# A change to a kernel

A Trainium2 kernel in raw Bass. Each change is traced through the code before it is run; then its result is given, and at the end why.

## The inputs

From the reference program:

~~~python
D_MODEL = 2048
BATCH = 1
SEQ = 256
DEPTH = 1
N_BRANCH = 4
BRANCH_W = 1024
POOL_W = BRANCH_W
POOL_WINDOWS = (2, 4, 8, 16)
POOL_GROUPS = len(POOL_WINDOWS)
POOL_GW = POOL_W // POOL_GROUPS
SGU_W = BRANCH_W
SGU_HEADS = 8
SGU_HD = SGU_W // SGU_HEADS
CHUNK = 128
N_Q_HEADS = 16
N_KV_HEADS = 2
Q_PER_KV = N_Q_HEADS // N_KV_HEADS
HEAD_DIM = 64
ATTN_W = N_Q_HEADS * HEAD_DIM
KV_W = N_KV_HEADS * HEAD_DIM
WINDOW = 128
BLOCK = 128
NUM_BUCKETS = 32
MAX_DISTANCE = 128
CONV_W = BRANCH_W
CONV_K = 31
ALPHA = (2 * DEPTH) ** 0.25
BETA = (8 * DEPTH) ** -0.25
LN_EPS = 1e-5
IN_SPLITS = (POOL_W, POOL_W,
             SGU_W, SGU_W, SGU_W,
             ATTN_W, KV_W, KV_W, ATTN_W,
             2 * CONV_W, CONV_W,
             N_BRANCH * D_MODEL)
D_IN = sum(IN_SPLITS)
SPLIT_POINTS = [int(p) for p in np.cumsum(IN_SPLITS)[:-1]]
MEM_LEN = 256
EPS = 1e-6
NEG = -1e30
BIG = 1e30
NSA_HEADS = 8
NSA_KV_HEADS = 2
NSA_GROUP = NSA_HEADS // NSA_KV_HEADS
NSA_DK = 128
def setup_inputs(seed=0):
    out = dict(first_inputs(seed))
    for name, value in second_inputs(seed + 1).items():
        if name != "x":
            out[name + "_2"] = value
    return out
def setup_inputs(seed=0):
    import zlib
    import numpy as np
    out = dict(_drawn_inputs(seed))
    spreads = {}
    factors = {'pool_scale': 5.426,
     'sgu_ln_g': 8.0,
     'sgu_ln_b': 8.0,
     'sgu_b': 4.556,
     'attn_sinks': 8.0,
     'rel_bias': 4.983,
     'conv_b': 8.0,
     'conv_ln_g': 6.306,
     'conv_ln_b': 6.868,
     'g_q_2': 3.012,
     'g_kc_2': 7.906,
     'g_ks_2': 5.666,
     'g_kw_2': 5.455,
     'b_gk_2': 3.682,
     'g_gla_out_2': 3.175,
     'g_cross_2': 8.0,
     'g_mem_2': 8.0,
     'g_cq_2': 8.0,
     'g_ck_2': 8.0,
     'g_ffn_2': 8.0}
    for name, (base, spread) in spreads.items():
        noise = np.random.default_rng([zlib.crc32(name.encode()), seed]).standard_normal(out[name].shape)
        drawn = base * np.exp(spread * noise) if base else spread * noise
        out[name] = jnp.asarray(drawn.astype(out[name].dtype))
    for name, factor in factors.items():
        out[name] = (out[name] * factor).astype(out[name].dtype)
    return out
~~~

## The kernel

This version passes the check below. Parts that the changes do not touch are left out, as marked.

~~~python
import math
from contextlib import ExitStack
import concourse.bass as bass
import numpy as np
from concourse import mybir
F32 = mybir.dt.float32
F32R = mybir.dt.float32r
ALU = mybir.AluOpType
ACT = mybir.ActivationFunctionType
AX = mybir.AxisListType.X
P = 128
NT = 2
D = 2048
KB = 1024
NR = 5
NH = 4
ALPHA = 2.0 ** 0.25
LN_EPS = 1e-5
RMS_EPS = 1e-6
BRANCH = 1024
NEG = -1e30
AHEAD = 4.0
COLS = [range(0, 4), range(4, 9), range(9, 16)]
SLOPES = [2.0 ** -(h + 1) for h in range(8)]
def offsets(sizes):
    at, out = 0, {}
    for name, n in sizes:
        out[name] = (at, at + n)
        at += n
    return out, at
PP, PP_N = offsets([("conv_w", 248), ("conv_b", 8), ("sgu_b", 8), ("g_mix", 16), ("g_mem", 16), ("g_cross", 16),
                    ("g_ffn", 16), ("pool_scale", 8), ("g_q", 1), ("g_kc", 1), ("g_ks", 1), ("g_kw", 1), ("g_cq", 1),
                    ("g_ck", 1), ("g_nsa", 1), ("g_gla", 2), ("pe_k", 32), ("pe_v", 32), ("sinks", 16),
                    ("b_gate", 24)])
CC, CC_N = offsets([("ident", 128), ("upper", 256), ("sel", 144), ("diag", 128), ("anyvis", 2), ("cmp", 240),
                    ("dist", 256), ("fold", 30)])
S1 = dict(kv=(6144, 6400), q0=(5120, 5632), q1=(5632, 6144), cg0=(6400, 6912), cg1=(6912, 7424),
          dg0=(8448, 8960), dv0=(7424, 7936), dg1=(8960, 9472), dv1=(7936, 8448), dd0=(9472, 9984),
          dd1=(9984, 10496), v0=(3072, 3584), v1=(3584, 4096), u0=(2048, 2560), u1=(2560, 3072),
          bg0=(4096, 4608), bg1=(4608, 5120), a0=(0, 512), a1=(512, 1024), ag0=(1024, 1536), ag1=(1536, 2048))
for _i in range(4):
    for _n in range(4):
        S1[f"g{_i}{_n}"] = (10496 + _i * D + _n * 512, 10496 + _i * D + _n * 512 + 512)
S2 = dict(ql=(2584, 3096), kl=(3096, 3608), vl0=(3608, 4120), vl1=(4120, 4632), rl0=(4648, 5160), rl1=(5160, 5672),
          q0=(0, 512), q1=(512, 1024), kcvc=(1024, 1536), ksvs=(1536, 2048), kwvw=(2048, 2560))
class Count:
    def __init__(self, sem):
        self.sem, self.value, self.when = sem, 0, {}
def due(tok):
    if tok is None:
        return 0.0
    if isinstance(tok, list):
        return max([due(x) for x in tok] + [0.0])
    return tok[0].when.get(tok[1], 0.0)
def elements(pattern):
    n = 1
    for _, size in pattern.ap[1:]:
        n *= size
    return n
def estimate(made, kind):
    done = made.ins
    n = max([elements(done.outs[0])] + [elements(x) for x in done.ins[:1]])
    if kind == "dve":
        return 0.16 + n / 960
    if kind == "act":
        return 0.2 + n / 1200
    n = elements(done.outs[0])
    if done.is_transpose:
        return 0.109
    kind = done.ins[0].dtype
    if kind == F32R:
        return (n + 32) / 2400 if n > 96 else 0.213
    if kind == F32:
        return 2 * max(0.11, n / 1200)
    return 0.107 + n / 2400
class Lane:
    def __init__(self, engine, sem, kind):
        self.engine, self.count, self.waited = engine, Count(sem), {}
        self.now, self.kind = 0.0, kind
    def wait(self, *tokens):
        for tok in tokens:
            if tok is None:
                continue
            if isinstance(tok, list):
                self.wait(*tok)
                continue
            count, value = tok
            self.now = max(self.now, due(tok) + 0.1)
            if self.waited.get(count, 0) < value:
                self.waited[count] = value
                self.engine.wait_ge(count.sem, value)
    def do(self, fn, *tokens):
        self.wait(*tokens)
        self.count.value += 1
        made = fn(self.engine)
        self.now += estimate(made, self.kind)
        self.count.when[self.count.value] = self.now
        made.then_inc(self.count.sem, 1)
        return (self.count, self.count.value)
    def then(self, fn, *tokens):
        return self.do(fn, self.last(), *tokens)
    def silent(self, fn):
        self.now += estimate(fn(self.engine), self.kind)
    def last(self):
        return (self.count, self.count.value)
    def dma(self, out, in_, count, *tokens):
        self.wait(*tokens)
        count.value += 16
        self.engine.dma_start(out, in_).then_inc(count.sem, 16)
        return (count, count.value)
def build(nc, dr, out):
    ctx = ExitStack()
    with ctx:
        body(nc, dr, out, ctx)
def body(nc, dr, out, ctx):
    def sem(name):
        return ctx.enter_context(nc.semaphore(name))
# ... lines 118 to 121 left out
    def region(name, kib):
        where[name] = cursor[0]
        cursor[0] += int(kib * KB)
# ... lines 125 to 145 left out
    region("st", 0.875)
    assert cursor[0] <= end, (cursor[0], end)
    names = [0]
    def at(reg, shape, dt=F32, off=0, name=None):
        names[0] += 1
        return nc.alloc_sbuf_tensor_at(name or f"t{names[0]}_{reg}", [P] + list(shape), dt, offset=where[reg] + int(off))
    raw = at("raw", [NR, 1024])
    whi = at("whi", [NH, 1024], F32R)
    wlo = at("wlo", [NH, 1024], F32R)
    pp = at("pp", [PP_N])
    cc = at("cc", [CC_N])
    def par(name, a=0, b=None):
        lo, hi = PP[name]
        return pp[:, lo + a:(hi if b is None else lo + b)]
    def con(name, a=0, b=None):
        lo, hi = CC[name]
        return cc[:, lo + a:(hi if b is None else lo + b)]
    ident = con("ident")
    banks = [ctx.enter_context(nc.psum_tensor(f"ps{i}", [P, 512], F32)) for i in range(8)]
    V = Lane(nc.vector, sem("s_dve"), "dve")
    S = Lane(nc.scalar, sem("s_act"), "act")
    T = Lane(nc.tensor, sem("s_pe"), "pe")
    SP = Lane(nc.sync, sem("s_sp"), "sp")
    def ready(*toks):
        while max([due(x) for x in toks]) > T.now - 0.6:
            yield
    raw_landed = [Count(sem(f"s_raw{i}")) for i in range(NR)]
    n_loads = [0]
    def load(dst, src, *tokens):
        n_loads[0] += 1
        return SP.dma(dst, src, Count(sem(f"s_load{n_loads[0]}")), *tokens)
    bg_free = {b: None for b in (4, 5, 6, 7)}
    flags = {}
# ... lines 179 to 181 left out
        def __init__(self, pool, ring):
            self.pool, self.turn, self.tok = pool, 0, None
            self.lo, self.n, self.at = ring[0], ring[1], 0
        def start(self):
            self.tok = [V.last(), S.last(), T.last()]
        def bank(self):
            b = self.pool[self.turn % len(self.pool)]
            self.turn += 1
            T.wait(bg_free[b])
            return b
        def freed(self):
            return bg_free[self.pool[self.turn % len(self.pool)]]
        def stat(self, n):
            if self.at + n > self.n:
                self.at = 0
            a = self.lo + self.at
            self.at += n
            return st[:, a:a + n]
        def v(self, *fns, after=None, n=None):
            V.wait(self.tok, after)
            for fn in fns:
                tok = V.do(fn)
            self.tok = tok
            return tok
        def s(self, *fns, after=None, n=None):
            S.wait(self.tok, after)
            for fn in fns:
                tok = S.do(fn)
            self.tok = tok
            return tok
        def pe(self, fns, after=None):
            T.wait(self.tok, after)
            for fn in fns[:-1]:
                T.silent(fn)
            self.tok = T.do(fns[-1])
            return self.tok
    class Operand:
        def __init__(self, reg, kts, off=0):
            self.hi = at(reg, [kts, 256], F32R, off)
            self.lo = at(reg, [kts, 256], F32R, off + kts * 1024)
            self.ready = [None] * kts
    def split_into(op, kt, n, src, tok, scale=1.0, scales=None, behind=None):
        if scales is None:
            a = S.do(lambda e: e.activation(op.hi[:, kt:kt + n, :], src, ACT.Copy, scale=scale), tok, behind)
            b = V.do(lambda e: e.scalar_tensor_tensor(out=op.lo[:, kt:kt + n, :], in0=src, scalar=scale,
                                                      in1=op.hi[:, kt:kt + n, :].bitcast(F32), op0=ALU.mult,
                                                      op1=ALU.subtract), a, behind)
        else:
            for k in range(n):
                sc = scales(kt + k)
# ... lines 232 to 241 left out
    def turn_start(c, kt, src, tok):
        b = c.bank()
        ps = banks[b][:].rearrange("p (k n) -> p k n", k=2)
        T.wait(tok)
        for k in range(2):
            for t in range(NT):
                fn = lambda e, k=k, t=t: e.transpose(ps[:, k, t * P:(t + 1) * P], src(t, kt + k), ident)
                if k == 1 and t == 1:
                    got = T.do(fn)
                else:
                    T.silent(fn)
        return b, ps, got
    def turn_seq(c, op, kts, src, tok, scale=1.0, scales=None, behind=None):
        def finish():
            k0, b, ps, got = pend.pop()
            c.tok = bg_free[b] = split_into(op, k0, 2, ps, got, scale, scales, behind)
# ... lines 258 to 267 left out
    units, chunks = [], []
    def unit(name, w, n, kts, op, use, rows=None, need=(), k0=0, flip=False):
        u = dict(name=name, w=w, n=n, kts=kts, op=op, use=use, rows=rows, index=len(units),
                 need=need, k0=k0, flip=flip)
        per = w.shape[2]
        assert kts % per == 0 and per * n <= 1024, (name, kts, per, n)
        for c in range(kts // per):
            chunks.append((u, c, per))
        units.append(u)
# ... lines 277 to 281 left out
    def pump(most=10 ** 6):
        while sent[0] < min(most, len(chunks)) and (sent[0] < NR or sent[0] - NR in raw_free):
            d = sent[0]
            u, c, per = chunks[d]
            n = per * u["n"]
            tok = SP.dma(raw[:, d % NR, 0:n], u["w"][c].rearrange("p k n -> p (k n)"), raw_landed[d % NR],
                         raw_free.get(d - NR))
            ch_split[d] = ("raw", tok)
            sent[0] += 1
    hl = {"n": 0, "pe": {}}
    hl_slot = {}
    def split_chunk(d):
        u, c, per = chunks[d]
        tok = ch_split[d][1]
        if u["rows"] is not None:
            return
        n = per * u["n"]
        k = hl["n"]
        hl["n"] += 1
        hl_slot[d] = k
        free = hl["pe"].get(k - NH)
        s = k % NH
        a = S.do(lambda e: e.activation(whi[:, s, 0:n], raw[:, d % NR, 0:n], ACT.Copy), tok, free)
# ... lines 305 to 309 left out
    def pe_chunk(d):
# ... lines 311 to 313 left out
        first, last = c == 0, (c + 1) * per == u["kts"]
        if u["rows"] is not None:
            if first:
                T.wait(slot_free[i][0], slot_free[i][1])
            w = raw[:, d % NR, 0:per * n].rearrange("p (k n) -> p k n", n=n)
            for k in range(per):
# ... lines 320 to 322 left out
                if k == per - 1:
                    tok = T.do(fn)
                else:
                    T.silent(fn)
            raw_free[d] = tok
# ... lines 328 to 336 left out
            T.wait(op.ready[u["k0"] + c * per + k])
        toks = []
        if u["flip"]:
            T.wait(slot_free[i][0], slot_free[i][1])
            for k in range(per):
                at_ = slice(k * n, k * n + P)
                for j, (w, x) in enumerate(((whi, op.hi), (whi, op.lo), (wlo, op.hi))):
                    fn = lambda e, x=x, w=w, k=k, j=j, at_=at_: e.matmul(
                        banks[2 * i][:, 0:256], w[:, s, at_], x[:, k, :], start=(k == 0 and j == 0),
                        stop=(k == per - 1 and j == 2))
                    if k == per - 1 and j == 2:
                        tok = T.do(fn)
                    else:
                        T.silent(fn)
            step()
            hl["pe"][hl_slot[d]] = tok
            slot_free[i] = [u["use"](0, banks[2 * i], tok)] * 2
            flags[u["name"]] = True
            return
        for t in range(NT):
            if first:
                T.wait(slot_free[i][t])
            bk = banks[2 * i + t]
            for k in range(per):
                kt = c * per + k
                for j, (x, w) in enumerate(((op.hi, h), (op.lo, h), (op.hi, l))):
                    fn = lambda e, x=x, w=w, kt=kt, k=k, t=t, j=j, bk=bk: e.matmul(
                        bk[:, 0:n], x[:, u["k0"] + kt, t * P:(t + 1) * P], w[:, k, :],
                        start=(kt == 0 and j == 0), stop=(kt == u["kts"] - 1 and j == 2))
                    if k == per - 1 and j == 2:
                        toks.append(T.do(fn))
                    else:
                        T.silent(fn)
            if t == 0:
                step()
        hl["pe"][hl_slot[d]] = toks[1]
        if last:
            for t in range(NT):
                slot_free[i][t] = u["use"](t, banks[2 * i + t], toks[t])
            flags[u["name"]] = True
    def inverse_rms(c, x, scratch, r, r3, width, after=None):
        n = int(np.prod(x.shape[1:]))
        c.v(lambda e: e.tensor_tensor(scratch, x, x, ALU.mult), after=after, n=n)
        c.v(lambda e: e.tensor_reduce(r3, scratch, AX, ALU.add), n=n)
        c.v(lambda e: e.tensor_scalar(r, r, 1.0 / width, RMS_EPS, ALU.mult, ALU.add), n=8)
        c.s(lambda e: e.activation(r, r, ACT.Sqrt), n=1800)
        return c.v(lambda e: e.reciprocal(r, r), n=8)
    def norm(c, x, scratch, after=None, extra=None):
        rows, lead, width = x.shape[0], list(x.shape[1:-1]), x.shape[-1]
        n = int(np.prod(lead))
        r = c.stat(n)[0:rows, :]
        r3 = r if len(lead) == 1 else r.rearrange("p (a b) -> p a b", a=lead[0])
        inverse_rms(c, x, scratch, r, r3, width, after)
        c.v(lambda e: e.tensor_tensor(x, x, r3.unsqueeze(len(lead) + 1).to_broadcast([rows] + lead + [width]),
                                      ALU.mult), n=n * width)
        return c.tok
    def root(c, r, eps):
        c.v(lambda e: e.tensor_scalar(r, r, eps, None, ALU.add), n=8)
        c.s(lambda e: e.activation(r, r, ACT.Sqrt), n=1800)
        return c.v(lambda e: e.reciprocal(r, r), n=8)
    def turn_start_in_place(c, buf, col, tok):
        b = c.bank()
        T.wait(tok)
        for k in range(2):
            for t in range(NT):
                fn = lambda e, k=k, t=t: e.transpose(banks[b][:, k * 256 + t * P:k * 256 + (t + 1) * P],
                                                     buf[:, t, col + k * P:col + (k + 1) * P], ident)
                got = T.do(fn) if (k and t) else T.silent(fn)
        return b, got
    def turn_in_place(c, jobs):
        def finish():
            (buf, col, tok, scale, *other), b, got = pend.pop()
            dst = other[0] if other else buf[:, :, col:col + 256]
            src = banks[b][:].rearrange("p (k n) -> p k n", k=2)
            if scale is None:
                fn = lambda e: e.activation(dst, src, ACT.Copy)
            else:
                fn = lambda e: e.activation(dst, src, ACT.Copy, scale=scale)
            c.tok = bg_free[b] = S.do(fn, got)
        pend = []
        for job in jobs:
            if len(c.pool) == 1 and pend:
                finish()
            yield from ready(job[2], *[bg_free[b] for b in c.pool if len(c.pool) == 1])
            pend.insert(0, (job,) + turn_start_in_place(c, job[0], job[1], job[2]))
            if len(pend) > 1:
                finish()
            yield
        finish()
    def attend(c, nh, nk, scores, bias, L, PT, values, emit, factor=None, sinks=None, gate=(),
               rows=None):
        yield from ready(c.tok, c.freed())
        b = c.bank()
        c.pe([lambda e, h=h: e.matmul(banks[b][:, h * nk:(h + 1) * nk], scores(h)[0], scores(h)[1], start=True,
                                      stop=True) for h in range(nh)])
        yield
        L3 = L[:, 0:nh * nk].rearrange("p (h k) -> p h k", h=nh)
        src = banks[b][:, 0:nh * nk].rearrange("p (h k) -> p h k", h=nh)
        if bias is not None:
            bg_free[b] = c.v(*bias(src, L3))
            src = L3
        mx, nm, sm = c.stat(nh), c.stat(nh), c.stat(nh)
        c.v(lambda e: e.tensor_reduce(mx, src, AX, ALU.max), n=nh * nk)
        if sinks is not None:
            ex = c.stat(nh)
            c.v(lambda e: e.tensor_tensor(mx, mx, sinks, ALU.max), n=8)
            c.v(lambda e: e.tensor_tensor(ex, sinks, mx, ALU.subtract),
                lambda e: e.tensor_scalar(nm, mx, -1.0, None, ALU.mult), n=8)
        elif rows is not None:
            c.v(lambda e: e.scalar_tensor_tensor(out=nm, in0=mx, scalar=-1.0, in1=rows[0], op0=ALU.mult,
                                                 op1=ALU.mult), after=rows[1])
        else:
            c.v(lambda e: e.tensor_scalar(nm, mx, -1.0, None, ALU.mult), n=8)
        fns = [lambda e, h=h: e.activation(L3[:, h, :], src[:, h, :], ACT.Exp, bias=nm[:, h:h + 1],
                                           scale=rows[0][:, h:h + 1] if rows else 1.0,
                                           accum_out=sm[:, h:h + 1]) for h in range(nh)]
        if sinks is not None:
# ... lines 454 to 465 left out
        if sinks is not None:
            r = V.do(lambda e: e.tensor_tensor(sm, sm, ex, ALU.add), r)
        r = V.do(lambda e: e.reciprocal(sm, sm), r)
        if factor is not None:
            r = V.do(lambda e: e.tensor_tensor(sm, sm, factor, ALU.mult), r)
# ... lines 471 to 475 left out
        b = c.bank()
        w = values(0, 0).shape[-1]
        nkt = nk // P
        c.pe([lambda e, h=h, k=k: e.matmul(banks[b][:, h * w:(h + 1) * w], PT[:, (h * nkt + k) * P:(h * nkt + k + 1) * P],
# ... lines 480 to 507 left out
    py = at("H0", [NT, 1024])
# ... lines 509 to 511 left out
    G = at("W", [NT, 512])
    yc, yd = Operand("Y0a", 8), Operand("Y1a", 8)
    yb, ya = Operand("Y0a", 8), Operand("Y1a", 8)
    X = at("H0", [NT, D])
    mop = Operand("A", 16)
    def in1(name, use, need=()):
        lo, hi = S1[name]
        unit(name, dr["w_in"][name], hi - lo, 16, xop, use, need=need)
    def keep(dst, name, free=None):
        def use(t, ps, tok):
            d = dst(t)
            last_use[name] = S.do(lambda e: e.activation(d, ps[:, 0:d.shape[-1]], ACT.Copy), tok,
                                  last_use[free] if free else last_use["x_split"])
            return last_use[name]
        return use
    def keep_silu(dst, name, free=None):
        def use(t, ps, tok):
            d = dst(t)
            a = S.do(lambda e: e.activation(d, ps[:], ACT.Tanh, scale=0.5), tok,
                     last_use[free] if free else last_use["x_split"])
            last_use[name] = V.do(lambda e: e.scalar_tensor_tensor(out=d, in0=d, scalar=1.0, in1=ps[:], op0=ALU.add,
                                                                   op1=ALU.mult), a)
            return last_use[name]
        return use
    def halves_of(buf):
        return [lambda t, i=i: buf[:, t, i * 512:(i + 1) * 512] for i in range(2)]
# ... lines 538 to 542 left out
    def use_dg(i):
        def use(t, ps, tok):
            d = glu[:, t, i * 512:(i + 1) * 512]
            last_use[f"dg{i}{t}"] = S.do(lambda e: e.activation(d, ps[:], ACT.Tanh, scale=0.5), tok)
            return last_use[f"dg{i}{t}"]
        return use
    def use_dv(i):
        def use(t, ps, tok):
            d = glu[:, t, i * 512:(i + 1) * 512]
            r = V.do(lambda e: e.scalar_tensor_tensor(out=d, in0=d, scalar=1.0, in1=ps[:], op0=ALU.add,
                                                      op1=ALU.mult), tok, last_use[f"dg{i}{t}"])
            last_use[f"dv{i}"] = r
            return r
        return use
# ... lines 557 to 559 left out
    def branch_units(i, op, first):
        for n in range(4):
            def use_g(t, ps, tok):
                last_use[f"G{t}"] = S.do(lambda e: e.activation(G[:, t, :], ps[:], ACT.Tanh, scale=0.5), tok,
                                         last_use.get(f"G{t}"))
                return last_use[f"G{t}"]
            def use_b(t, ps, tok, n=n):
                m = merged[:, t, n * 512:(n + 1) * 512]
                d = m if first else G[:, t, :]
                r = V.do(lambda e: e.scalar_tensor_tensor(out=d, in0=G[:, t, :], scalar=1.0, in1=ps[:], op0=ALU.add,
                                                          op1=ALU.mult), tok, last_use[f"G{t}"])
                last_use[f"G{t}"] = r
                if not first:
                    last_use[f"G{t}"] = V.do(lambda e: e.tensor_tensor(m, m, G[:, t, :], ALU.add), r,
                                             last_use[f"m{n}"])
                last_use[f"m{n}"] = last_use[f"G{t}"]
                return r
# ... lines 577 to 588 left out
    for i, d in enumerate(halves_of(pa)):
        in1(f"a{i}", keep(d, f"a{i}", "conv"))
    for i, d in enumerate(halves_of(pg)):
        in1(f"ag{i}", keep_silu(d, f"ag{i}", "conv"))
    branch_units(1, yb, False)
    branch_units(0, ya, False)
    def use_out(n):
        def use(t, ps, tok):
            d = X[:, t, n * 512:(n + 1) * 512]
            r = V.do(lambda e: e.scalar_tensor_tensor(out=d, in0=d, scalar=ALPHA, in1=ps[:], op0=ALU.mult,
                                                      op1=ALU.add), tok, last_use["x"])
            last_use["wo"] = r
            return r
        return use
# ... lines 603 to 605 left out
    def until(*names_):
        while not all(flags.get(x) for x in names_):
            yield
    def bias_table():
# ... lines 610 to 649 left out
    def attention_part(c, parity):
        yield from until("attn_start", "B1")
        c.tok = last_use["attn_start"]
        L, PT = LP1[:, 2 * parity, :], LP1[:, 2 * parity + 1, :]
        p0 = 64 * parity
        for t in range(NT):
            nk = P * (t + 1)
            nh = 512 // nk
            for g0 in [8 * g + parity + 2 * i for g in range(2) for i in range(0, 4, nh)]:
                heads = slice(g0, g0 + 2 * nh - 1, 2)
                g = g0 // 8
                def bias(ps, L3):
                    V.wait(last_use["B1"])
                    return [lambda e: e.scalar_tensor_tensor(out=L3, in0=ps, scalar=0.125,
                                                             in1=B1[:, heads, nk - 1::-1], op0=ALU.mult,
                                                             op1=ALU.add)]
                def emit(i, ps, inv):
                    V.wait(last_use["cg1"])
                    h = g0 + 2 * i
                    o, z = q1s[:, t, h * 64:h * 64 + 64], cg[:, t, h * 64:h * 64 + 64]
                    return lambda e: e.scalar_tensor_tensor(out=o, in0=ps, scalar=inv, in1=z, op0=ALU.mult,
                                                            op1=ALU.mult)
                yield from attend(
                    c, nh, nk,
                    lambda i: (qT[p0:p0 + 64, (g0 + 2 * i) // 2, t * P:(t + 1) * P], kT[p0:p0 + 64, g, 0:nk]),
                    bias, L, PT, lambda i, k: kv[:, k, 128 + g * 64:192 + g * 64], emit,
                    sinks=par("sinks")[:, heads], gate=("cg0", "cg1"))
        last_use[f"attn{parity}"] = c.tok
        flags[f"attn{parity}"] = True
    def attention_end():
        yield from until("attn0", "attn1")
        c = C1
        c.pool = [4, 5]
        a = [last_use["attn0"], last_use["attn1"]]
        yield from turn_seq(c, yc, range(0, 8, 2), lambda t, k: q1s[:, t, k * P:(k + 1) * P], a, scale=0.5)
        last_use["attn"] = [V.last(), T.last(), S.last()]
        flags["attn"] = True
    def layer_norm_rows(c, x, t_rows):
# ... lines 688 to 696 left out
        for i in range(2):
            xx = x[:, :, i * 512:(i + 1) * 512]
            def row(j):
                return rows2[:, j, i * 512:(i + 1) * 512].unsqueeze(1).to_broadcast([P, NT, 512])
# ... lines 701 to 706 left out
            yield
    def conv():
        c = C3
        yield from until("dv0", "dv1", "B1")
# ... lines 711 to 713 left out
        for q in range(0, 8, 4):
            c.tok = gT
            for j in range(30, -1, -1):
                sh = 30 - j
                fns = []
                for kt in range(q, q + 4):
                    y = acc[:, kt, sh:256]
                    x = glu[:, kt % 2, (kt // 2) * 256:(kt // 2) * 256 + 256 - sh]
                    w = par("conv_w", kt * 31 + j, kt * 31 + j + 1)
                    if j == 30:
                        fns.append(lambda e, x=x, y=y, w=w: e.tensor_scalar(y, x, w, None, ALU.mult))
                    else:
                        fns.append(lambda e, x=x, y=y, w=w: e.scalar_tensor_tensor(out=y, in0=x, scalar=w, in1=y,
                                                                                   op0=ALU.mult, op1=ALU.add))
                c.v(*fns)
                yield 2 if "attn" in flags else 4
            a = c.v(*[lambda e, kt=kt: e.tensor_scalar(acc[:, kt, :], acc[:, kt, :], 0.5, par("conv_b", kt, kt + 1),
                                                       ALU.mult, ALU.add) for kt in range(q, q + 4)])
            yield
            for i in range(q // 2, q // 2 + 2):
# ... lines 734 to 736 left out
                for t in range(NT):
                    for k in range(2):
                        o = t * 256 + k * P
                        fn = lambda e, t=t, k=k, o=o: e.transpose(banks[b][:, o:o + P],
                                                                  acc[:, 2 * i + k, t * P:(t + 1) * P], ident)
                        got = T.do(fn) if (k and t) else T.silent(fn)
                yield
                bg_free[b] = S.do(lambda e: e.activation(glu[:, :, 256 * i:256 * i + 256],
                                                         banks[b][:].rearrange("p (t n) -> p t n", t=2), ACT.Copy),
                                  got)
        c.tok = bg_free[b]
# ... lines 748 to 758 left out
        yield from turn_seq(c, yd, range(0, 8, 2), lambda t, k: glu[:, t, k * P:(k + 1) * P], c.tok, scale=0.25)
        last_use["conv"] = [V.last(), T.last(), S.last()]
        flags["conv"] = True
    def sgu():
        c = C1
# ... lines 764 to 766 left out
        c.tok = last_use["v1"]
# ... lines 768 to 773 left out
        for t in range(NT):
            for g in range(2):
# ... lines 776 to 782 left out
                bg_free[b] = c.v(*[lambda e, h=4 * g + i, i=i: e.scalar_tensor_tensor(
                    out=su[:, t, h * P:(h + 1) * P], in0=banks[b][:, i * P:(i + 1) * P],
                    scalar=par("sgu_b", h, h + 1), in1=su[:, t, h * P:(h + 1) * P], op0=ALU.add, op1=ALU.mult)
                    for i in range(4)], after=last_use["u1"])
                yield
# ... lines 788 to 794 left out
    def pool():
        c = C2
        yield from until("conv", "sgu")
        t_pm = load(pm[:], dr["pool_mat"], last_use["sgu_rows"])
        t_pw = load(pw[:], dr["pool_w"], last_use["sgu"])
        yield from until("a0", "a1", "ag0", "ag1")
        c.pool = [4, 5, 6, 7]
        c.tok = last_use["sgu"]
        c.v(lambda e: e.tensor_scalar(par("pool_scale"), par("pool_scale"), 0.5, None, ALU.mult))
        s0 = c.tok
        for i in range(0, 8, 2):
# ... lines 806 to 837 left out
        yield from turn_seq(c, ya, range(0, 8, 2), lambda t, k: py[:, t, k * P:(k + 1) * P], c.tok,
                            scales=lambda k: par("pool_scale", k, k + 1), behind=[T.last()])
        last_use["pool"] = [V.last(), T.last(), S.last()]
        flags["pool"] = True
    def finish_one():
        c = C2
        yield from until("pool")
        last_use["x"] = load(X[:], dr["x"], last_use["pool"])
        yield from until("g03")
        free = T.last()
        for n in range(4):
            yield from until(f"b0{n}")
            yield from turn_seq(c, mop, [4 * n, 4 * n + 2], lambda t, k: merged[:, t, k * P:(k + 1) * P],
                                last_use[f"m{n}"], scale=0.5, behind=[free])
        flags["merged"] = True
# ... lines 853 to 863 left out
    CM, CL = Chain([6, 7], (0, 64)), Chain([4, 5, 6, 7], (64, 64))
    CG, CK, CA, CB = (Chain([4 + i], (32 * i, 32)) for i in range(4))
    def x_stats(c, n, after=None):
        c.v(*[lambda e, t=t: e.bn_stats(xst[:, t, n, :], X[:, t, n * 512:(n + 1) * 512]) for t in range(NT)],
            after=after)
    def x_mean_var(c):
        mv = c.stat(4).rearrange("p (t b) -> p t b", t=2)
        c.v(*[lambda e, t=t: e.bn_aggr(mv[:, t, :], xst[:, t, :, :].rearrange("p a b -> p (a b)"))
              for t in range(NT)])
        return mv
    def x_rms(c, col):
        mv = x_mean_var(c)
        r = keepers[:, col:col + 2]
        c.v(lambda e: e.tensor_tensor(r, mv[:, :, 0], mv[:, :, 0], ALU.mult))
        c.v(lambda e: e.tensor_tensor(r, r, mv[:, :, 1], ALU.add))
        return root(c, r, RMS_EPS)
    def mem_stats():
# ... lines 881 to 888 left out
        for k in range(0, 16, 2):
            split_into(memop, k, 2, memT32[:, k:k + 2, :], t_m, scales=lambda k: par("g_mem", k, k + 1),
                       behind=[c.tok] if k == 0 else None)
            yield
        mv = c.stat(4).rearrange("p (t b) -> p t b", t=2)
# ... lines 894 to 905 left out
        def use_mem(t, ps, tok, i=i):
            return S.do(lambda e: e.activation(ckv[i][:, t, :], ps[:], ACT.Copy, scale=keepers[:, t:t + 1]),
                        tok, last_use["rmem"])
        unit(nm_, dr["w_" + nm_], 512, 16, memop, use_mem, need=("mem",))
    def ln_one():
# ... lines 911 to 922 left out
        for n in range(4):
            x = X[:, :, n * 512:(n + 1) * 512]
            def row(i):
                return lnrow2[:, i, n * 512:(n + 1) * 512].unsqueeze(1).to_broadcast([P, NT, 512])
# ... lines 927 to 933 left out
            yield from turn_seq(c, hop, [4 * n, 4 * n + 2], lambda t, k: X[:, t, k * P:(k + 1) * P], a,
                                scales=lambda k: par("g_mix", k, k + 1), behind=[t_w])
        c.tok = b
        x_rms(c, 2)
# ... lines 938 to 947 left out
    def rscale(t):
        return keepers[:, 2 + t:3 + t]
    def keep2(dst, name):
        def use(t, ps, tok):
            d = dst(t)
            n = d.shape[-1]
            r = S.do(lambda e: e.activation(d, ps[:, 0:n], ACT.Copy, scale=rscale(t)), tok, last_use["rx"],
                     last_use["free2"])
            last_use[name] = r
            return r
        return use
    def in2(name, n, use):
        unit("2" + name, dr["w_in2"][name], n, 16, hop, use, need=("x1",))
# ... lines 961 to 964 left out
    def use_hid(which):
        def use(t, ps, tok):
            r = S.do(lambda e: e.activation(hid[:], ps[:, 0:256], ACT.Copy), tok, last_use["free2"],
                     last_use.get("hk"))
            last_use["hid" + which] = r
            flags["hid" + which] = True
            return r
        return use
    aT = at("Y0a", [256], off=4096)
    def use_ga(t, ps, tok):
        last_use["ga"] = S.do(lambda e: e.activation(aT[0:40, :], ps[0:40, 0:256], ACT.Copy), tok, last_use["free2"])
        return last_use["ga"]
    def use_rl(i):
        def use(t, ps, tok):
            d = rl[:, t, i * 512:(i + 1) * 512]
            a = S.do(lambda e: e.activation(d, ps[:], ACT.Tanh, scale=half_r[:, t:t + 1]), tok, last_use["rx"],
                     last_use["free2"])
            r = V.do(lambda e: e.scalar_tensor_tensor(out=d, in0=d, scalar=1.0, in1=ps[:], op0=ALU.add,
                                                      op1=ALU.mult), a)
            last_use[f"rl{i}"] = r
            return r
        return use
    units2 = dict(
# ... lines 988 to 998 left out
        rl1=lambda: in2("rl1", 512, use_rl(1)),
        ck1=lambda: unit("ck1", dr["w_ck1"], 256, 32, lambda l: kp[:, l, :], use_hid("k"), rows=32),
        cv1=lambda: unit("cv1", dr["w_cv1"], 256, 32, lambda l: kp[:, l, :], use_hid("v"), rows=32, need=("hk",)))
    for name in "ql ga kl q0 q1 ksvs kcvc vl0 vl1 ck1 kwvw rl0 rl1 cv1".split():
        units2[name]()
# ... lines 1004 to 1010 left out
    q12 = at("Y0b", [2, 256], off=4096)
    zer = at("Y0b", [384], mybir.dt.bfloat16, off=6144)
    kcT = at("Y0b", [2, 16], off=7680)
    hT = at("Y0b", [2, 30], off=7808)
# ... lines 1015 to 1018 left out
    def pair(buf, h, col=0):
        return buf[:, h % 2, col + (h // 2) * 256:col + (h // 2) * 256 + 256]
    def gla():
# ... lines 1022 to 1034 left out
        g = gw[:, :, 0:24]
        c.v(lambda e: e.tensor_tensor(g, g, par("b_gate").unsqueeze(1).to_broadcast([P, NT, 24]), ALU.add))
        c.s(lambda e: e.activation(g, g, ACT.Tanh, scale=0.5))
        c.v(lambda e: e.tensor_scalar(g, g, 1.0, 0.5, ALU.add, ALU.mult),
            lambda e: e.memset(zer[:], 0.0),
            lambda e: e.tensor_scalar(par("g_gla"), par("g_gla"), 0.5, None, ALU.mult))
        last_use["gates"] = c.tok
        flags["gates"] = True
# ... lines 1043 to 1090 left out
        def finish_head(h):
            c.tok = [out_tok[h], norm_tok[0]]
            norm_tok[0] = norm(c, vl[:, :, h * 256:(h + 1) * 256], gsq[:])
# ... lines 1094 to 1132 left out
        def weigh(h, j):
# ... lines 1134 to 1140 left out
            all_ = dflat[j][:, 0:o]
            c.tok = [behind_all, summed.get((h - 1, j))]
            c.v(*[lambda e, i=i, w=w: e.tensor_tensor(
                w, b3[:, :, i:16], b3[:, :, i:i + 1].to_broadcast([P, 16, 16 - i]), ALU.subtract)
# ... lines 1145 to 1152 left out
        def some():
            if ahead:
                kept = c.tok
                ahead.pop(0)()
                c.tok = kept
        def plan(h, behind):
            ahead.append(lambda: prelude(h, behind))
            for j in range(len(COLS)):
                ahead.append(lambda j=j: weigh(h, j))
        plan(0, behind_all)
        pv_tok = None
        for h in range(4):
# ... lines 1165 to 1173 left out
            for C, a_ in long_:
                for j0 in range(0, 64 * C, P):
                    n = min(P, 64 * C - j0)
                    o = C * 64 if j0 == 0 else 256 + C * 64 - P
                    fns.append(lambda e, a_=a_, j0=j0, n=n, o=o, C=C: e.matmul(
                        banks[b][0:n, o:o + 64], kpr[:, a_ + j0:a_ + j0 + n], q12[:, 0, 64 * C:64 * C + 64],
                        start=False, stop=False, skip_group_check=True))
            for C, s, a_ in short:
                n, p0, i0 = 16 * s, 64 * (C % 2), 64 * C + 16 * s
                o = i0 if C < 2 else 256 + i0 - P
                fns.append(lambda e, a_=a_, n=n, p0=p0, o=o, i0=i0: e.matmul(
                    banks[b][p0:p0 + n, o:o + 16], kpr[:, a_:a_ + n], q12[:, 1, i0:i0 + 16], start=False,
# ... lines 1186 to 1245 left out
        yield from turn_seq(c, oop, range(0, 8, 2), lambda t, k: vl[:, t, k * P:(k + 1) * P], c.tok,
                            scales=lambda k: par("g_gla", k % 2, k % 2 + 1), behind=[T.last()])
        norm(c, ckv[0][:].rearrange("p t (h d) -> p (t h) d", d=P), qlkl[:, 0, :].rearrange("p (h d) -> p h d", d=P))
        a = c.v(lambda e: e.tensor_scalar(par("g_cq"), par("g_cq"), P ** -0.5, None, ALU.mult))
        yield
        yield from turn_in_place(c, [(ckv[0], 0, a, par("g_ck")), (ckv[0], 256, a, par("g_ck"))])
        last_use["gla"] = c.tok
        flags["gla"] = True
    LP = at("Y1a", [4, 512])
# ... lines 1255 to 1258 left out
    def compress_operand(c, col, pe, after=None):
        fns = []
        for l1 in range(2):
            for h in range(2):
                s = kcvc[:, h, col:col + 256].rearrange("p (w l) -> p l w", l=16)[:, :, l1:l1 + 15]
                d = kp[:, 16 * l1:16 * l1 + 16, 15 * h:15 * h + 15]
                fns.append(lambda e, s=s, d=d, l1=l1: e.tensor_tensor(
                    d, s, pe[:, 16 * l1:16 * l1 + 16].unsqueeze(2).to_broadcast([P, 16, 15]), ALU.add))
        return c.v(*fns, after=after)
    def small_out(c, which, t_w2):
# ... lines 1269 to 1284 left out
        yield
        dst = kcn if which == "k" else vc
        bg_free[b] = c.v(lambda e: e.tensor_scalar(dst[0:15, :, :].rearrange("p h d -> p (h d)"),
                                                   banks[b][0:15, 0:256], 0.5, None, ALU.mult))
# ... lines 1289 to 1298 left out
        bg_free[b] = c.s(*[lambda e, h=h: e.activation(kcT[:, h, 0:15], banks[b][:, 16 * h:16 * h + 15], ACT.Copy,
                                                       scale=par("g_kc")) for h in range(2)])
    def compress():
        c = CK
# ... lines 1303 to 1307 left out
        c.v(lambda e: e.memset(kp[:, :, 30:32], 0.0))
        flags["kp_k"] = compress_operand(c, 0, par("pe_k"))
        yield
        yield from until("kp_kdone", "hidk")
        flags["kp_v"] = compress_operand(c, 256, par("pe_v"), after=flags["kp_kdone"])
        yield
        yield from small_out(c, "k", t_w2)
# ... lines 1315 to 1331 left out
        c.v(lambda e: e.tensor_reduce(sm, L3, AX, ALU.add))
        c.v(lambda e: e.reciprocal(sm, sm))
        c.v(lambda e: e.tensor_tensor(sm3, sm3, gw[:, :, 0:24:3], ALU.mult), after=last_use["gates"])
        c.v(lambda e: e.tensor_tensor(sm3, sm3, con("anyvis").unsqueeze(2).to_broadcast([P, 2, 8]), ALU.mult))
# ... lines 1336 to 1341 left out
        for g in range(4):
# ... lines 1343 to 1345 left out
            for i in range(4):
                fn = lambda e, i=i: e.transpose(banks[b][0:15, i * P:(i + 1) * P], L3[:, 4 * g + i, :], ident)
                got = T.do(fn) if i == 3 else T.silent(fn)
            turned[g] = bg_free[b] = S.do(lambda e: e.activation(LP[0:15, g, :], banks[b][0:15, :], ACT.Copy), got, a)
            yield
        for g in range(4):
# ... lines 1352 to 1354 left out
            for i in range(4):
                fn = lambda e, i=i: e.matmul(banks[b][:, i * P:(i + 1) * P], LP[0:15, g, i * P:(i + 1) * P],
                                             vc[0:15, g % 2, :], start=True, stop=True)
                got = T.do(fn) if i == 3 else T.silent(fn)
            o = o_nsa[:, g // 2, (g % 2) * 512:(g % 2) * 512 + 512]
            bg_free[b] = V.do(lambda e: e.tensor_tensor(o, o, banks[b][:], ALU.add), got, a)
            yield
        c.tok = bg_free[b]
        norm(c, o_nsa[:].rearrange("p t (h d) -> p (t h) d", d=P), LP3[:])
        yield from until("2rl1")
        yield from turn_seq(c, oop, range(8, 16, 2), lambda t, k: o_nsa[:, t, (k - 8) * P:(k - 7) * P], c.tok,
                            scales=lambda k: par("g_nsa"), behind=[T.last()])
    def nsa_prep():
        c = CA
        yield from until("2q0", "2q1")
        c.pool = [6]
        c.start()
        c.v(lambda e: e.tensor_scalar(par("g_q"), par("g_q"), P ** -0.5, None, ALU.mult))
        a = norm(c, nq[:].rearrange("p t (h d) -> p (t h) d", d=P), LP3[:])
        yield
        yield from turn_in_place(c, [(nq, 256 * i, a, par("g_q")) for i in range(4)])
        yield from keys_ready(c, "ksvs", ksvs, "g_ks")
        last_use["nsa_ready"] = c.tok
        flags["nsa_ready"] = True
    def keys_ready(c, nm, buf, gain):
        yield from until("2" + nm)
        x4 = buf[:, :, 0:256].rearrange("p t (h d) -> p t h d", d=P)
        a = norm(c, x4, LP3[:, 0:4, :].rearrange("p (t h) d -> p t h d", t=2), after=last_use[nm])
        yield
        yield from turn_in_place(c, [(buf, 0, a, par(gain))])
        flags[nm + "T"] = True
    def nsa_part(c, base):
# ... lines 1387 to 1389 left out
        c.tok = [last_use["nsa_ready"], last_use["gates"], last_use["y0a"]]
        L, PT = LP[:, base // 2, :], LP[:, base // 2 + 1, :]
# ... lines 1392 to 1400 left out
                def bias(ps, L3):
                    return [lambda e, i=i: e.scalar_tensor_tensor(
                        out=L3[:, i, :], in0=con("dist", 256 - nk, 256), scalar=SLOPES[g0 + i], in1=ps[:, i, :],
                        op0=ALU.mult, op1=ALU.add) for i in range(nh)]
                def emit(i, ps, inv):
                    o = o_nsa[:, t, (g0 + i) * P:(g0 + i + 1) * P]
                    if part == 0:
                        return lambda e: e.tensor_scalar(o, ps, inv, None, ALU.mult)
                    return lambda e: e.scalar_tensor_tensor(out=o, in0=ps, scalar=inv, in1=o, op0=ALU.mult,
                                                            op1=ALU.add)
# ... lines 1411 to 1416 left out
    def use_add(n):
        def use(t, ps, tok):
            d = X[:, t, n * 512:(n + 1) * 512]
            last_use["add"] = V.then(lambda e: e.tensor_tensor(d, d, ps[:], ALU.add), tok)
            return last_use["add"]
        return use
# ... lines 1423 to 1427 left out
    LX = at("Y0a", [8, 512])
# ... lines 1429 to 1433 left out
    def cross_in():
        c = CG
        yield from until("wp0", "gla")
        c.start()
        c.pool = [4, 5]
        free = c.tok
        for n in range(4):
            yield from until(f"wp{n}")
            yield from turn_seq(c, cop, [4 * n, 4 * n + 2], lambda t, k: X[:, t, k * P:(k + 1) * P],
                                last_use["add"], scales=lambda k: par("g_cross", k, k + 1), behind=free)
        flags["cross_in"] = True
    def cross_norm():
        c = CK
        yield from until("wp0")
        c.start()
        for n in range(4):
            yield from until(f"wp{n}")
            x_stats(c, n, after=last_use["add"])
        last_use["rx2"] = x_rms(c, 4)
        flags["x2"] = True
    def use_cq(t, ps, tok):
        last_use["cq"] = S.do(lambda e: e.activation(cqs[:, t, :], ps[:], ACT.Copy, scale=keepers[:, 4 + t:5 + t]), tok,
                              last_use["rx2"])
        return last_use["cq"]
    unit("cq", dr["w_cq"], 512, 16, cop, use_cq, need=("x2",))
    def cross_q():
        c = CG
        yield from until("cq", "cross_in")
        c.start()
        yield from turn_in_place(c, [(cqs, 0, last_use["cq"], par("g_cq"), cqT[:, :, 0:256]),
                                     (cqs, 256, last_use["cq"], par("g_cq"), cqT[:, :, 256:512])])
        flags["cqT"] = True
    def cross_rms():
        c = CK
        yield from until("cq")
        c.start()
        r = cqr[:]
        last_use["cqr"] = inverse_rms(c, cqs[:].rearrange("p t (h d) -> p (t h) d", d=P), csq[:], r, r, P)
        flags["cqr"] = True
    def cross(i):
# ... lines 1474 to 1478 left out
        def emit(h, ps, inv):
            o = co[:, t, (g0 + h) * P:(g0 + h + 1) * P]
            return lambda e: e.tensor_scalar(o, ps, inv, None, ALU.mult)
        yield from attend(c, 2, 256, lambda h: (pair(cqT, g0 + h)[:, t * P:(t + 1) * P], pair(ckv[0], g0 + h)), None,
                          LX[:, 2 * i, :], LX[:, 2 * i + 1, :], lambda h, k: ckv[1][:, k, (g0 + h) * P:(g0 + h + 1) * P],
                          emit, rows=(cqr[:, 4 * t + g0:4 * t + g0 + 2], last_use["cqr"]))
        flags[f"cross{i}"] = True
    def cross_out():
        c = CG
        yield from until("cross0", "cross1", "cross2", "cross3")
        c.pool = [4, 5, 6, 7]
        c.start()
        yield from turn_seq(c, coop, [0, 2], lambda t, k: co[:, t, k * P:(k + 1) * P], c.tok)
# ... lines 1492 to 1494 left out
    Z = Operand.__new__(Operand)
# ... lines 1496 to 1512 left out
    def ffn_norm():
        c = CK
        yield from until("wc0")
        c.start()
        for n in range(4):
            yield from until(f"wc{n}")
            x_stats(c, n, after=last_use["add"])
        x_rms(c, 6)
        r = keepers[:, 6:8]
        c.v(lambda e: e.tensor_scalar(half[:, 0:2], r, 0.5, None, ALU.mult))
        last_use["half"] = c.v(lambda e: e.tensor_tensor(half[:, 2:4], r, half[:, 0:2], ALU.mult))
        flags["x3"] = True
    def use_gate(n):
        def use(t, ps, tok):
            a = S.do(lambda e: e.activation(G[:, t, :], ps[:], ACT.Tanh, scale=half[:, t:t + 1]), tok,
                     last_use["half"], last_use[f"z{n - 1}"] if n else [V.last(), T.last()])
            return V.do(lambda e: e.scalar_tensor_tensor(out=G[:, t, :], in0=G[:, t, :], scalar=1.0, in1=ps[:],
                                                         op0=ALU.add, op1=ALU.mult), a)
        return use
    def use_up(n):
        def use(t, ps, tok):
            r = V.then(lambda e: e.scalar_tensor_tensor(out=G[:, t, :], in0=ps[:], scalar=half[:, 2 + t:3 + t],
                                                        in1=G[:, t, :], op0=ALU.mult, op1=ALU.mult), tok)
            last_use[f"up{n}"] = r
            return r
        return use
# ... lines 1539 to 1542 left out
    def use_final(n):
        def use(t, ps, tok):
            d = X[:, t, n * 512:(n + 1) * 512]
            r = V.then(lambda e: e.tensor_tensor(d, d, ps[:], ALU.add), tok)
            SP.dma(out[t * P:(t + 1) * P, n * 512:(n + 1) * 512], d, outs, r)
            return r
        return use
# ... lines 1550 to 1588 left out
        def ok():
            if (c + 1) * per == u["kts"] and not all(flags.get(x) for x in u["need"]):
                return False
            if u["rows"] is not None:
                return flags.get("kp_" + u["name"][1]) is not None
            return all(u["op"].ready[u["k0"] + k] is not None for k in range(c * per, (c + 1) * per))
# ... lines 1595 to 1619 left out
    def put(name, a):
        cc[:, CC[name][0]:CC[name][1]] = a
# ... lines 1622 to 1632 left out
        tok = i[:, None] + P * tt
# ... lines 1634 to 1658 left out
def kernel(**inputs):
# ... lines 1660 to 1664 left out
    def give(name, a):
        a = np.ascontiguousarray(a)
        arrays[name] = a
        return nc.dram_tensor(name, a.shape, mybir.dt.from_np(a.dtype), kind="ExternalInput").ap()
    def pack(name, blocks, per):
        flat, spans, off = [], [], 0
        for b in blocks:
            K, n = b.shape
            flat.append(b.reshape(K // P // per, per, P, n).transpose(0, 2, 1, 3).reshape(-1))
            spans.append((off, K // P // per, n))
            off += K * n
        ap = give(name, np.concatenate(flat))
        return [ap[o:o + c * P * per * n].rearrange("(c p k n) -> c p k n", p=P, k=per, n=n) for o, c, n in spans]
    def cols(w, width=512):
        return [w[:, a:a + width] for a in range(0, w.shape[1], width)]
# ... lines 1680 to 1703 left out
    def chan(v):
        return v.reshape(-1, P).T
    def rows(v, n=P):
        return np.broadcast_to(v[None], (n,) + v.shape)
    pp = {
# ... lines 1709 to 1735 left out
    dr["toep"] = nc.dram_tensor("toep", [16, 384], F32).ap()
    out = nc.dram_tensor("out", [256, D], F32, kind="ExternalOutput").ap()
# ... lines 1738 to 1741 left out
~~~

## The check

Each version is built for the chip and then run in the instruction-level simulator with its race detector on. The run must end, and the outputs must be finite and agree with the reference within bounds. A version can fail by a data race, a semaphore race, a deadlock, NaN or inf, wrong values, a read of memory that it has not written, or a refusal by the build. The simulator fills memory that was never written with NaN and refuses most reads of bytes that still belong to an earlier tile.

## Change 1, to the kernel above

~~~diff
--- before.py
+++ after.py
@@ -5,6 +5,7 @@
 from concourse import mybir
 F32 = mybir.dt.float32
 F32R = mybir.dt.float32r
+I32 = mybir.dt.int32
 ALU = mybir.AluOpType
 ACT = mybir.ActivationFunctionType
 AX = mybir.AxisListType.X
@@ -20,6 +21,7 @@
 BRANCH = 1024
 NEG = -1e30
 AHEAD = 4.0
+GUESS = 1.835257741510155e-20
 COLS = [range(0, 4), range(4, 9), range(9, 16)]
 SLOPES = [2.0 ** -(h + 1) for h in range(8)]
 def offsets(sizes):
@@ -379,8 +381,7 @@
         c.v(lambda e: e.tensor_tensor(scratch, x, x, ALU.mult), after=after, n=n)
         c.v(lambda e: e.tensor_reduce(r3, scratch, AX, ALU.add), n=n)
         c.v(lambda e: e.tensor_scalar(r, r, 1.0 / width, RMS_EPS, ALU.mult, ALU.add), n=8)
-        c.s(lambda e: e.activation(r, r, ACT.Sqrt), n=1800)
-        return c.v(lambda e: e.reciprocal(r, r), n=8)
+        return inverse_root(c, r)
     def norm(c, x, scratch, after=None, extra=None):
         rows, lead, width = x.shape[0], list(x.shape[1:-1]), x.shape[-1]
         n = int(np.prod(lead))
@@ -392,8 +393,25 @@
         return c.tok
     def root(c, r, eps):
         c.v(lambda e: e.tensor_scalar(r, r, eps, None, ALU.add), n=8)
+        if flags.get("conv"):
+            return inverse_root(c, r)
         c.s(lambda e: e.activation(r, r, ACT.Sqrt), n=1800)
         return c.v(lambda e: e.reciprocal(r, r), n=8)
+    def inverse_root(c, r):
+        assert flags.get("conv")
+        rows, n = r.shape
+        y, q = par("conv_w", 0, n)[0:rows, :], par("conv_w", 16, 16 + n)[0:rows, :]
+        steps = [lambda e: e.tensor_scalar(y.bitcast(I32), r.bitcast(I32), 1, 0x7fffffff, ALU.logical_shift_right,
+                                           ALU.bitwise_xor),
+                 lambda e: e.tensor_scalar(y, y, GUESS, None, ALU.mult)]
+        for i in range(3):
+            steps += [lambda e: e.tensor_tensor(q, y, y, ALU.mult),
+                      lambda e: e.scalar_tensor_tensor(out=q, in0=q, scalar=-0.5, in1=r, op0=ALU.mult, op1=ALU.mult),
+                      lambda e, i=i: e.scalar_tensor_tensor(out=r if i == 2 else y, in0=q, scalar=1.5, in1=y,
+                                                            op0=ALU.add, op1=ALU.mult)]
+        for fn in steps:
+            c.v(fn)
+        return c.tok
     def turn_start_in_place(c, buf, col, tok):
         b = c.bank()
         T.wait(tok)
~~~

### Trace

1. Hunks in order.
 - The header adds `I32` and `GUESS = 1.835257741510155e-20`. No memory is touched.
 - `inverse_rms` loses an ACT square root and a DVE reciprocal on `r`, and calls `inverse_root(c, r)` instead.
 - `root` takes the same path once `flags["conv"]` is set, and otherwise keeps Sqrt and reciprocal.
 - `inverse_root` is new: eleven DVE instructions over `r`, with `y` = `pp` columns 0..n and `q` = columns 16..16+n, both inside `conv_w`. It has an assertion on `flags["conv"]` and one on the rank of `r` through `rows, n = r.shape`. No PSUM bank, semaphore or allocation is added.

2. Is the bit trick right? For r = 1.0 the bits are 0x3f800000. Shifted by one they are 0x1fc00000, and xor with 0x7fffffff gives 0x603fffff, about 1.5·2^65 = 5.53e19. Times `GUESS` this is 1.0155, where 1 is wanted. For r = 1.5: 0x1fe00000 becomes 0x601fffff = 1.25·2^65, giving 0.846 against 0.8165, a ratio of 1.037. For r = 2: 0x5fffffff is about 2^65, giving 0.677 against 0.7071, a ratio of 0.957. For r = 3: 0x5fdfffff = 1.75·2^64, giving 0.592 against 0.577, a ratio of 1.026. At r = 4 the pattern repeats at half size. The worst start is about 4.3% off.

3. Do three trips suffice, and is each the Newton step? `q = y*y`, then `q = (q * -0.5) * r`, then `(q + 1.5) * y`, which is y(1.5 - 0.5·r·y²). The relative error goes from e to about 1.5e²: 0.043, 0.0028, 1.2e-5, 2e-10. Rounding then dominates. Trips i = 0 and i = 1 write `y`; trip i = 2 writes `r`, and that instruction reads only `q` and `y`. `i=i` binds early, so the late-binding suspicion is answered by that default. The step that writes `q` over itself is elementwise with equal patterns.

4. Range: r is a mean square plus 1e-6, or a variance plus eps, so it is positive and finite. At r = 1e-6 the raw word is near 5e22, far below fp32 overflow, and y² is 1e6. `GUESS` is a normal fp32 number. No NaN arises here.

5. Operand legality. The first instruction has int32 input and output with two bit operations, `logical_shift_right` and `bitwise_xor`. The Trainium skill's page on DVE scalar operands and raw-bit mode says shifts and XOR are exact on the 32-bit lane and an immediate is then a raw 32-bit pattern. Arithmetic is kept out of this instruction: the multiplication by `GUESS` is a separate fp32 one. The value 0x7fffffff fits a signed 32-bit integer. How the builder encodes a Python integer here is not printed; the operand form itself conforms. All operands are in SBUF, start at partition 0 (`[0:rows, :]`), and are 4-byte aligned.

6. Sizes. Does `y` run into `q`? The printed uses of `norm` have n = 16 for `nq` (2×8) and for `o_nsa` (2×8), n = 8 for `ckv[0]`, n = 4 in `keys_ready` and n = 2 in `finish_head`. `cqr` is indexed up to 8 columns. `keepers[:, col:col + 2]` has 2. At n = 16, `y` is columns 0..15 and `q` is 16..31; they meet without overlap, and 32 is inside 248.

7. Rank. `norm` passes `c.stat(n)[0:rows, :]`, which is 2-D, while the 3-D view is only `r3`. `x_rms` passes a 2-D slice. The call in `layer_norm_rows` is left out; a slice such as `mv[:, :, 1]` would be 2-D as well, as `x_rms` uses `mv[:, :, 0]` against a 2-D `r`.

8. Who last reads `conv_w`? The printed loop in `conv` reads `par("conv_w", kt * 31 + j, ...)` in `c.v(*fns)`, for q = 0 then q = 4, j from 30 to 0. `flags["conv"] = True` stands after both. Every such read is therefore already issued on DVE when `inverse_root` may run. The first write of `y` waits for `c.tok`, which is the `tensor_scalar` issued just before it in both callers. That semaphore value counts every earlier DVE instruction, and the skill's PSUM page gives VectorE as a strict FIFO queue. The write cannot overtake a taps read.

9. Two chains share `y` and `q`. Suppose chain A's last instruction is DVE number 100, reading both. Chain B must then issue at least its eps `tensor_scalar`, number 101, before its first scratch write, number 102, which waits for 101. Reaching 101 covers 100. There is no `yield` inside `inverse_root`, so the generators cannot interleave its steps. Within the helper, each `c.v(fn)` has one function and starts with `V.wait(self.tok, after)`, so even the read of a small result just written is guarded; a plain list in one `c.v` would not have been.

10. The assertion. Can `inverse_rms` run before conv ends? The second half starts from the `wo` result: `pool` has `until("conv", "sgu")`, `finish_one` has `until("pool")`, and projections through `in2` need `x1`. `nsa_prep` awaits `2q0`, `keys_ready` the same kind of flag, and `cross_rms` awaits `cq`. The user possible earlier, `layer_norm_rows`, has left-out lines; through `root` it falls back to the old path until the flag is set. Nothing printed trips the assertion.

11. Removed waits. Formerly DVE waited for the Sqrt, and so for every earlier ScalarE instruction, before writing `r` and then `x`. Does anything printed lean on that? In `nsa_prep`, `c.start()` takes `S.last()` before `norm`. `keys_ready` passes `after=last_use[nm]` to the first squaring. `cross_rms` and `ffn_norm` start with `c.start()`. `finish_head` takes `out_tok[h]` and `norm_tok[0]`. The first reader of `x` in each case already waits for its producer, and the scaling writes the same `x`. A WAR against a later ScalarE reader in `gla` would lie in lines left out, which give no evidence either way.

12. Consumers of the result. `return c.tok` is the token of the instruction that writes `r`. `last_use["rx2"] = x_rms(c, 4)` hands it to `use_cq`, whose ScalarE copy waits for it. `last_use["cqr"]` reaches `attend` as `rows[1]` and is given as `after` to the `nm` instruction; the printed Exp list reads `rows[0]`, and its issue is left out. The scaling in `norm` goes through `c.v`, waiting for the new `c.tok`.

13. Deadlock: every wait names a token already counted on its lane, and fewer ScalarE instructions add none. The changed `now` values alter only the order of generator steps.

14. Weighing. No fault was found. The riskiest new access is the write of `y` over `conv_w`, shared by all chains; it is closed by `V.wait(self.tok, after)` on the `tensor_scalar` directly before it, together with `flags["conv"]`. What remains is an ordering in `gla` that may have leaned on the removed Sqrt wait, and the encoding of the integer immediate. The forecast is that this version will pass.

Verdict before the run: it passes the check (chance of passing: 79 in 100).

### Result

The version passed the check. It also gave the right result on a Trainium2 chip.

## Why change 1 passed

A near version failed with a data race:

~~~text
RaceCondition: Single-core race (core 0)
READ(t4_pp_52) without proper synchronization with prior op WRITE(t4_pp_52) which is DVE instruction #960, but this READ is only synchronized with DVE instructions through #959.
Prior Instruction I-9650 : DVE TensorScalarPtr wait:S[s_dve]>=959 out=[dt.int32@t4_pp_52_set:[[449, 128], [1, 2]]] in=[dt.int32@t55_st_103_set:[[8, 128], [1, 2]], 1, 2147483647] op0=AluOpType.logical_shift_right reverse0=False op1=AluOpType.bitwise_xor reverse1=False apply_transpose=False is_tensor_scalar_addr=False is_scalar_tensor_tensor=False is_tensor_tensor_scan=False negate_second_output=False  update:S[s_dve]++1
[cut]
~~~

From that version to this one:

~~~diff
--- before.py
+++ after.py
@@ -410,5 +410,7 @@
                       lambda e, i=i: e.scalar_tensor_tensor(out=r if i == 2 else y, in0=q, scalar=1.5, in1=y,
                                                             op0=ALU.add, op1=ALU.mult)]
-        return c.v(*steps)
+        for fn in steps:
+            c.v(fn)
+        return c.tok
     def turn_start_in_place(c, buf, col, tok):
         b = c.bank()
~~~

The place most easily broken is inside `inverse_root`, where each of the eleven DVE instructions reads what the previous one wrote. `Chain.v` waits once, `V.wait(self.tok, after)`, and then issues its whole list without further waits. The new code therefore calls it once per instruction: `for fn in steps:` / `c.v(fn)`. Each call waits for the token of the previous one.

The near version had `return c.v(*steps)`. Its message names DVE instruction #960, the shift and xor writing `t4_pp_52`, which waits on `s_dve` >= 959. A later READ of `t4_pp_52` is synchronized only through #959. The reader is cut from the message; it is likely the multiplication by `GUESS`, the next function in the list, which reads `y`.

The message shows the missing order, and the Trainium skill's page on VectorE agrees that the DRAIN after each DVE op does not make a same-engine read after write safe: in this check such a read on VectorE needs a wait or an explicit drain before it.

The scratch itself is safe by code. The taps of `conv_w` are read before `flags["conv"] = True`, and the `tensor_scalar` before the helper, whose completion the first scratch write awaits, follows all earlier DVE work.

The trace in hindsight. The forecast was right. Step 9 decided it: each `c.v(fn)` waits, and "a plain list in one `c.v` would not have been" guarded, which is what the near run showed.

The recounted numbers hold: eleven instructions, a worst start near 4%, columns 0..15 and 16..31 at n = 16.

The pass settles, for the checker, the integer immediate of step 5, the rank and assertion doubts of steps 7 and 10, and the `gla` ordering doubt of step 11; each rested on left-out lines or the builder. The chip result was also right.

To carry over. When an ACT and DVE pair is replaced by a chain of dependent DVE instructions, check that every one waits on its predecessor's semaphore value, and that a helper taking a list does not wait only once before the list.
